# A change to a kernel

A Trainium2 kernel in Tile for eight cores. Each change is traced through the code before it is run; then its result is given, and at the end why.

## The inputs

From the reference program:

~~~python
D_MODEL = 1024
BATCH = 1
SEQ = 512
DEPTH = 2
D_FF = 4 * D_MODEL
EPS = 1e-6
NEG_BIG = -1e30
M_HEADS = 4
M_DIM = D_MODEL // 16
M_WIDTH = M_HEADS * M_DIM
M_CONV = 4
M_CHUNK = 128
A_HEADS = 4
A_DIM = D_MODEL // 16
A_WIDTH = A_HEADS * 2 * A_DIM
ROT_DIM = A_DIM // 4
ROPE_THETA = 500000.0
Q_BLOCK = 128
H_HEADS = 4
H_DK = D_MODEL // 16
H_DV = D_MODEL // 16
H_WIDTH = H_HEADS * H_DV
H_CHUNK = 64
D_MIX = M_WIDTH + A_WIDTH + H_WIDTH
M_COLS = 4 * M_WIDTH + 2 * M_HEADS
A_COLS = 3 * A_WIDTH
H_COLS = 4 * H_WIDTH
D_IN = M_COLS + A_COLS + H_COLS
kernel_name = 'hymba_style_mlstm_diffattn_hgrn2'
_drawn_inputs = setup_float32
def setup_float32(seed: int = 0) -> dict:
    key = jax.random.key(0)
    ks = jax.random.split(key, 20)
    f32 = jnp.float32
    nrm = lambda k, shp, s: jax.random.normal(k, shp, f32) * s
    f_bias = jnp.broadcast_to(jnp.linspace(3.0, 6.0, M_HEADS, dtype=f32), (DEPTH, M_HEADS))
    mlstm_gate_b = jnp.stack([nrm(ks[4], (DEPTH, M_HEADS), 0.1), f_bias + nrm(ks[5], (DEPTH, M_HEADS), 0.1)], axis=1)
    return {
        'x': jax.random.normal(ks[0], (BATCH, SEQ, D_MODEL), f32),
        'norm1_g': 1.0 + nrm(ks[1], (DEPTH, D_MODEL), 0.02),
        'w_in': nrm(ks[2], (DEPTH, D_MODEL, D_IN), D_MODEL ** -0.5),
        'mlstm_conv_w': nrm(ks[3], (DEPTH, M_CONV, 2 * M_WIDTH), M_CONV ** -0.5),
        'mlstm_gate_b': mlstm_gate_b,
        'mlstm_norm_g': 1.0 + nrm(ks[6], (DEPTH, M_DIM), 0.02),
        'diff_q_norm_g': 1.0 + nrm(ks[7], (DEPTH, A_DIM), 0.02),
        'diff_k_norm_g': 1.0 + nrm(ks[8], (DEPTH, A_DIM), 0.02),
        'diff_lambda': nrm(ks[9], (DEPTH, 4, A_DIM), 0.1),
        'diff_subln_g': 1.0 + nrm(ks[10], (DEPTH, 2 * A_DIM), 0.02),
        'hgrn_lb_param': nrm(ks[11], (DEPTH, H_HEADS * H_DK), 1.0),
        'hgrn_norm_g': 1.0 + nrm(ks[12], (DEPTH, H_DV), 0.02),
        'w_out': nrm(ks[13], (DEPTH, D_MIX, D_MODEL), D_MIX ** -0.5),
        'norm2_g': 1.0 + nrm(ks[14], (DEPTH, D_MODEL), 0.02),
        'w_up': nrm(ks[15], (DEPTH, D_MODEL, D_FF), D_MODEL ** -0.5),
        'w_down': nrm(ks[16], (DEPTH, D_FF, D_MODEL), D_FF ** -0.5),
    }
def setup_float32(seed=0):
    import zlib
    import numpy as np
    out = dict(_drawn_inputs(seed))
    spreads = {}
    factors = {'mlstm_norm_g': 8.0,
     'diff_q_norm_g': 4.968,
     'diff_k_norm_g': 4.705,
     'diff_subln_g': 4.471,
     'hgrn_lb_param': 3.101,
     'hgrn_norm_g': 8.0}
    for name, (base, spread) in spreads.items():
        noise = np.random.default_rng([zlib.crc32(name.encode()), seed]).standard_normal(out[name].shape)
        drawn = base * np.exp(spread * noise) if base else spread * noise
        out[name] = __import__('jax').numpy.asarray(drawn.astype(out[name].dtype))
    for name, factor in factors.items():
        out[name] = (out[name] * factor).astype(out[name].dtype)
    return out
def setup_inputs():
    return {k: jnp.asarray(v).astype(jnp.bfloat16) for k, v in setup_float32(0).items()}
~~~

## The kernel

This version passes the check below. Parts that the changes do not touch are left out, as marked.

~~~python
import math
import ml_dtypes
import numpy as np
import concourse.bass as bass
import concourse.tile as tile
from concourse import mybir
AF = mybir.ActivationFunctionType
ALU = mybir.AluOpType
AX = mybir.AxisListType
BF = mybir.dt.bfloat16
F32 = mybir.dt.float32
G8 = [list(range(8))]
T = 512
EPS = 1e-6
DBG = None
LEVELS = [64, 32, 16, 8, 4, 2, 1]
def input_shard_spec():
    c8 = ("core_a", "core_b", "hbm")
    return {
        "w_out": (None, None, c8),
        "w_up": (None, None, c8),
        "w_down": (None, c8, None),
    }
def _consts():
    bf = ml_dtypes.bfloat16
# ... lines 26 to 67 left out
        axis=1,
# ... lines 69 to 71 left out
def kernel(tc, ins, outs):
    nc = tc.nc
    C = _consts()
    pid = nc.partition_id()
    h4 = pid % 4
    def dump(name, ap):
        if DBG is not None:
            shp = list(ap.shape)
            d = nc.dram_tensor("dbg_" + name, shp, ap.dtype)
            DBG.append(("dbg_" + name, shp))
            nc.sync.dma_start(out=d[:] if len(shp) == 2 else d[:, :, :], in_=ap)
    with tc.tile_pool(name="sb", bufs=1) as sb, tc.tile_pool(name="wk", bufs=2) as wk, tc.tile_pool(
        name="ps", bufs=8, space=bass.MemoryType.PSUM
    ) as ps, tc.manual_schedule(engines={mybir.EngineType.PE, mybir.EngineType.SP}):
        nc.scalar.preload_act_table_set("natural_log_exp_and_others")
        def pt(name):
            return ps.tile([128, 512], F32, name=name, tag="b")
        def ptb(name):
            return ps.tile([128, 1024], BF, name=name, tag="b")
        V, S, PE, POOL = nc.vector, nc.scalar, nc.tensor, nc.gpsimd
        def warm(n, p):
            for _ in range(n):
                PE.matmul(p[:], cid[:], filler[:], start=True, stop=True)
        x_ap = ins["x"]
        xin = sb.tile([128, 4, 1024], BF, name="xin", tag="part")
        xo = sb.tile([128, 4, 128], BF, name="xo")
        cid = sb.tile([128, 128], BF, name="cid")
        spg = sb.tile([8, 128], BF, name="spg")
        spo = sb.tile([4, 128], BF, name="spo")
# ... lines 101 to 104 left out
        sp = sb.tile([16, 128], BF, name="sp")
        nc.vector.memset(sp[:], 0.0)
        rowp = sb.tile([1, 768], BF, name="rowp")
        nc.gpsimd.memset(rowp[:], 0.0)
        win = [sb.tile([128, 8, 514], BF, name=f"win{l}") for l in range(2)]
        wo = [sb.tile([128, 8, 128], BF, name=f"wo{l}") for l in range(2)]
        wu = [sb.tile([128, 8, 512], BF, name=f"wu{l}") for l in range(2)]
        wd = [sb.tile([128, 4, 1024], BF, name=f"wd{l}") for l in range(2)]
        cA = sb.tile([128, 384], BF, name="cA")
        cB = sb.tile([128, 17 * 128], BF, name="cB")
        cT = cB[:, 0:2048].bitcast(F32)
        trif = sb.tile([128, 128], F32, name="trif")
# ... lines 117 to 120 left out
        def load_win(l):
            w = ins["w_in"][l].rearrange("(k p) c -> p k c", p=128)
            def piece(dst, base, stride, n):
                nc.sync.dma_start(out=win[l][:, :, dst : dst + n], in_=w[:, :, bass.ds(h4 * stride + base, n)])
            return piece
        def load_win_a(l):
            piece = load_win(l)
            for j in (1, 0, 2):
                piece(128 * j, 1032 + 512 * j, 128, 128)
        def load_win_b(l):
            piece = load_win(l)
            for dst, base in (
                (0, 0), (64, 256), (192, 2824), (256, 768), (320, 3336), (386, 512), (450, 3080),
            ):
                piece(dst, base, 64, 64)
            piece(384, 1024, 1, 1)
            piece(385, 1028, 1, 1)
            piece(128, 2568, 64, 64)
        def load_rest(l):
            woap = ins["w_out"][l]
            nc.sync.dma_start(out=wo[l][:, 0:4, :], in_=woap[256:768, :].rearrange("(s p) c -> p s c", p=128))
            nc.sync.dma_start(out=wo[l][0:64, 4:8, :], in_=woap[0:256, :].rearrange("(s p) c -> p s c", p=64))
            nc.sync.dma_start(out=wo[l][64:128, 4:8, :], in_=woap[768:1024, :].rearrange("(s p) c -> p s c", p=64))
            nc.sync.dma_start(out=wu[l][:], in_=ins["w_up"][l].rearrange("(k p) c -> p k c", p=128))
            nc.sync.dma_start(out=wd[l][:], in_=ins["w_down"][l].rearrange("(k p) c -> p k c", p=128))
        with tc.If(pid < 4) as cmp:
            POOL.memset(win[1][:, :, 384:514], 0.0)
            load_win_a(0)
            nc.sync.dma_start(out=cA[:], in_=cA_d[:, :])
# ... lines 150 to 186 left out
        ones = sb.tile([128, 128], BF, name="ones")
        V.memset(ones[:], 1.0)
        filler = sb.tile([128, 512], BF, name="filler")
        POOL.memset(filler[:], 1.0)
        onesf = sb.tile([128, 128], F32, name="onesf")
        V.memset(onesf[:], 1.0)
        epst = sb.tile([128, 1], F32, name="epst")
        V.memset(epst[:], EPS)
        nrow = sb.tile([1, 512], F32, name="nrow")
        POOL.memset(nrow[:], -1e30)
        scol = sb.tile([128, 1], F32, name="scol")
        V.memset(scol[0:64, :], 1.0)
        V.memset(scol[64:128, :], 0.125)
        zr = sb.tile([128, 4], F32, name="zr")
# ... lines 201 to 203 left out
        gcol = sb.tile([128, 12], F32, name="gcol")
        V.tensor_copy(gcol[:, 0:8], p[:, 0:8])
        identf = sb.tile([128, 128], F32, name="identf")
        V.tensor_copy(identf[:], cid[:])
        sst = sb.tile([128, 4], F32, name="sst0")
        def first_stats(bs):
            for b in bs:
                xsq = wk.tile([128, 1024], BF, name="xsq", tag="xsq", bufs=1)
                S.activation(xsq[:], xin[:, b, :], AF.Square, accum_out=sst[:, b : b + 1])
        def x_tiles(nm):
            return [sb.tile([128, 8, 260], BF, name=f"x{nm}h{h}", tag=f"xall{h}", bufs=2) for h in range(2)]
        def xtok(xa, k, b):
            return xa[b // 2][:, k, 128 * (b % 2) : 128 * (b % 2) + 128]
        xall = x_tiles("0")
        xres = sb.tile([128, 512], F32, name="xres0")
        def first_res():
            p = ptb("xot")
            for b in range(4):
                PE.transpose(p[:, b * 128 : (b + 1) * 128], xo[:, b, :], cid[:])
            PE.transpose(p[:, 512:516], spo[:], cid[0:4, 0:4])
            V.tensor_copy(xres[:], p[:, 0:512])
            V.tensor_copy(gcol[:, 8:12], p[:, 512:516])
        def first_x(xlo=None):
            first_stats((0, 1))
            for k in range(8):
                p = ptb(f"xt{k}")
                g = gcol[:, k : k + 1]
                for b in range(4):
                    PE.transpose(p[:, b * 128 : (b + 1) * 128], xin[:, b, k * 128 : (k + 1) * 128], cid[:])
                for h in range(2):
                    ph = p[:, 256 * h : 256 * h + 256]
                    xh = xall[h][:, k, 0:256]
                    if xlo is not None or k % 4 == 3:
                        S.activation(xh, ph, AF.Copy, scale=g)
                    else:
                        V.tensor_scalar(xh, ph, g, None, op0=ALU.mult)
                    if xlo is not None:
                        V.scalar_tensor_tensor(xlo[h][:, k, :], ph, g, xh, op0=ALU.mult, op1=ALU.subtract)
                if xlo is None and k == 3:
                    first_stats((2,))
            first_stats((2, 3) if xlo is not None else (3,))
        pc = sb.tile([128, 16], F32, name="pc")
        rb = sb.tile([128, 768], F32, name="rb")
        nlam = sb.tile([128, 2], F32, name="nlam")
        dg = sb.tile([128, 2, 4, 128], BF, name="dg")
        def small_cols():
            p = ptb("spt")
            PE.transpose(p[:, 0:16], sp[:], cid[0:16, 0:16])
            V.tensor_copy(pc[:], p[:, 0:16])
        def small_rows(n):
            for a in range(0, n, 512):
                m = min(512, n - a)
                p = pt("rbp")
                PE.matmul(p[:, 0:m], ones[0:1, :], rowp[:, a : a + m], start=True, stop=True)
                S.copy(rb[:, a : a + m], p[:, 0:m])
        def params_a():
# ... lines 260 to 262 left out
            lp = sb.tile([128, 4, 64], F32, name="lp")
            rl = rb[:, 0:512].rearrange("p (a two d) -> p a two d", two=2, d=64)
            POOL.tensor_tensor(lp[:], rl[:, :, 0, :], rl[:, :, 1, :], op=ALU.mult)
            ls = sb.tile([128, 4], F32, name="ls")
            V.tensor_reduce(ls[:], lp[:], axis=AX.X, op=ALU.add)
            S.activation(ls[:], ls[:], AF.Exp)
            for l in range(2):
                V.tensor_tensor(nlam[:, l : l + 1], ls[:, 2 * l + 1 : 2 * l + 2], ls[:, 2 * l : 2 * l + 1], op=ALU.subtract)
                li = 0.8 - 0.6 * math.exp(-0.3 * l)
                V.tensor_scalar(nlam[:, l : l + 1], nlam[:, l : l + 1], -li, None, op0=ALU.add)
                POOL.tensor_scalar(
                    rb[:, 512 + 128 * l : 640 + 128 * l], rb[:, 512 + 128 * l : 640 + 128 * l], 1.0 - li, None, op0=ALU.mult
                )
        def lower_bound(p0, p1, shape, nm):
            mx = sb.tile(shape, F32, name=nm + "mx")
            e = [sb.tile(shape, F32, name=f"{nm}e{i}") for i in range(2)]
            V.tensor_tensor(mx[:], p0, p1, op=ALU.max)
            V.tensor_tensor(e[0][:], p0, mx[:], op=ALU.subtract)
            V.tensor_tensor(e[1][:], p1, mx[:], op=ALU.subtract)
            for i in range(2):
                S.activation(e[i][:], e[i][:], AF.Exp)
            V.tensor_tensor(mx[:], e[0][:], e[1][:], op=ALU.add)
            V.reciprocal(mx[:], mx[:])
            lb = sb.tile(shape, F32, name=nm + "lb")
            V.tensor_tensor(lb[:], e[1][:], mx[:], op=ALU.mult)
            return lb, e[0], mx
        def rstd_act(out, in_, scale, eps=True):
            if eps:
                S.activation(out, in_, AF.Ln, scale=scale, bias=epst[0 : in_.shape[0], :])
            else:
                S.activation(out, in_, AF.Ln, scale=scale)
            S.activation(out, out, AF.Exp, scale=-0.5)
        def rstd_into(r, ss, power, hs=slice(0, 4)):
            S.activation(r[:, hs], ss[:, hs], AF.Ln, scale=1.0 / 1024, bias=epst[:])
            S.activation(r[:, hs], r[:, hs], AF.Exp, scale=power)
        def token_rstd(ss, nm, power):
            r = sb.tile([128, 4], F32, name="tr" + nm, tag="tr")
            rstd_into(r, ss, power)
            return r
        def diag4(cols, nm):
            d = sb.tile([128, 4, 128], F32, name="d4" + nm, tag="d4")
            V.tensor_tensor(
                d[:], identf[:].unsqueeze(1).to_broadcast([128, 4, 128]),
                cols[:].unsqueeze(2).to_broadcast([128, 4, 128]), op=ALU.mult,
            )
            return d[:].rearrange("p b t -> p (b t)")
        def rank_sum(xh, ss, h):
            V.tensor_reduce(
                ss[:, 2 * h : 2 * h + 2], xh[:, :, 256:260].rearrange("p r (a b) -> p b r a", a=2), axis=AX.XY, op=ALU.add
            )
        def project(p, w, c0, xa, h, extra=None):
            hs = slice(256 * h, 256 * h + 256)
            for k in range(8):
                PE.matmul(p[:, hs], w[:, k, c0 : c0 + 128], xa[h][:, k, 0:256], start=k == 0, stop=extra is None and k == 7)
                if extra is not None:
                    PE.matmul(p[:, hs], w[:, k, c0 : c0 + 128], extra[h][:, k, :], start=False, stop=k == 7)
        def project_tok(w, xa, b):
            p = pt("ptok")
            for k in range(8):
                PE.matmul(p[:, 0:322], xtok(xa, k, b), w[:, k, 192:514], start=k == 0, stop=k == 7)
            return p
        def row_cast(p, cols, b0, n):
            r = wk.tile([128, 8], BF, name="rhl", tag="rhl")
            V.tensor_copy(r[:, 0:n], cols[:, b0 : b0 + n])
            V.tensor_tensor(r[:, 4 : 4 + n], cols[:, b0 : b0 + n], r[:, 0:n], op=ALU.subtract)
            for i in range(2):
                d = wk.tile([128, n, 128], BF, name="rd", tag=f"rd{i}")
                V.tensor_tensor(
                    d[:], cid[:].unsqueeze(1).to_broadcast([128, n, 128]),
                    r[:, 4 * i : 4 * i + n].unsqueeze(2).to_broadcast([128, n, 128]), op=ALU.mult,
                )
                PE.matmul(p, ones[:], d[:].rearrange("p b t -> p (b t)"), start=i == 0, stop=i == 1)
        def row_tile(nm):
            return sb.tile([128, 512], F32, name="rs" + nm, tag="rs")
        def row_rstd(rc, rs, h):
            p = pt("prs")
            row_cast(p[:, 0:256], rc, 2 * h, 2)
            S.copy(rs[:, 256 * h : 256 * h + 256], p[:, 0:256])
        def out_t(tok, mixT, h):
            p = ptb("mt")
            for j in range(2):
                PE.transpose(p[:, j * 128 : (j + 1) * 128], tok[:, 2 * h + j, :], cid[:])
            V.tensor_copy(mixT[:, 256 * h : 256 * h + 256], p[:, 0:256])
        def mixer_a(l, xa, sst, tok, mixT, sfx, pre=None):
            w = win[l]
            xlo = None
            if l == 0:
                xlo = [sb.tile([128, 8, 256], BF, name=f"xlo{h}", tag=f"gath{h}") for h in range(2)]
# ... lines 351 to 353 left out
            if l == 0:
                pk, pq = pt("pk"), pt("pq")
                for p_, c0 in ((pk, 128), (pq, 0)):
                    for h in range(2):
                        project(p_, w, c0, xa, h, xlo)
                first_res()
                rc = sb.tile([128, 4], F32, name="rc0a", tag="rc")
                rstd_into(rc, sst, -0.5)
            else:
                (pq, pk), ptoks, rc, _ = pre
                rank_sum(xa[1], sst, 1)
                rstd_into(rc, sst, -0.5, slice(2, 4))
                project(pk, w, 128, xa, 1)
                project(pq, w, 0, xa, 1)
            e4 = sb.tile([128, 4], F32, name="e4" + sfx, tag="Ae4")
            V.tensor_scalar(e4[:], sst[:], EPS / 1024, EPS * EPS, op0=ALU.mult, op1=ALU.add)
            ed = diag4(e4, "a" + sfx)
            if l == 0:
# ... lines 372 to 374 left out
            for j, p_ in ((1, pk), (0, pq)):
                us[j] = wk.tile([128, 512], F32, name="qu", tag="f0", bufs=2)
                S.copy(us[j][:], p_[:])
                sqs[j] = wk.tile([128, 512], BF, name="qsq", tag="qsq", bufs=2)
                S.activation(sqs[j][:], us[j][:], AF.Square)
                pgs[j] = wk.tile([128, 128], F32, name="pg", tag="pg", bufs=2)
                POOL.tensor_scalar(pgs[j][:], perm, g0[j], None, op0=ALU.mult)
            qf = sb.tile([128, 512], F32, name="qf" + sfx, tag="Aqf")
            kf = sb.tile([128, 512], F32, name="kf" + sfx, tag="Akf")
            mk = pt("mk")
            PE.matmul(mk[:], onesf[:], ed, start=True, stop=False)
            rots = {1: pt("rot1")}
            PE.matmul(rots[1][:], pgs[1][:], us[1][:], start=True, stop=True)
            PE.matmul(mk[:], bo, sqs[1][:], start=False, stop=True)
            rk = wk.tile([128, 512], F32, name="qr", tag="f3", bufs=1)
            rstd_act(rk[:], mk[:], 1.0, eps=False)
            rots[0] = pt("rot0")
            PE.matmul(rots[0][:], pgs[0][:], us[0][:], start=True, stop=True)
            mq = pt("mq")
            for b in range(4):
                PE.matmul(mq[:, 2 * b : 2 * b + 2], sqs[0][:, b * 128 : (b + 1) * 128], bo[:, 0:128:64], start=True, stop=True)
            qs = sb.tile([128, 4, 2], F32, name="qs" + sfx, tag="Aqs")
            V.tensor_tensor(
                qs[:], mq[:, 0:8].rearrange("p (b c) -> p b c", c=2), e4[:].unsqueeze(2).to_broadcast([128, 4, 2]), op=ALU.add
            )
            rstd_act(qs[:], qs[:], 1.0, eps=False)
            for j in (1, 0):
                t1 = wk.tile([128, 512], F32, name="t1", tag="f1", bufs=2)
                V.scalar_tensor_tensor(t1[:], us[j][:], g0[j], cosT, op0=ALU.mult, op1=ALU.mult)
                t2 = wk.tile([128, 512], F32, name="t2", tag="f2", bufs=2)
                V.tensor_tensor(t2[:], rots[j][:], sinT, op=ALU.mult)
                V.tensor_tensor((qf, t1)[j][:], t1[:], t2[:], op=ALU.add)
                if j == 1:
                    V.tensor_tensor(kf[:], t1[:], rk[:], op=ALU.mult)
            v = sb.tile([128, 4, 128], BF, name="v" + sfx, tag="Av")
# ... lines 410 to 421 left out
            def scores(i, idle=0):
                n = (i + 1) * 128
                es, dgs = [], []
                for c in range(2):
# ... lines 426 to 430 left out
                    mx = wk.tile([128, 1], F32, name="mx", tag="mx", bufs=8)
                    V.tensor_reduce(mx[:], s[:, 0:n], axis=AX.X, op=ALU.max, negate=True)
                    e = wk.tile([128, 512], BF, name="e", tag="e", bufs=6)
                    sm = wk.tile([128, 1], F32, name="sm", tag="sm", bufs=8)
# ... lines 435 to 438 left out
                    dg = wk.tile([128, 128], BF, name="dgr", tag="dgr", bufs=6)
# ... lines 440 to 446 left out
            def values(i, es, dgs, idle=0):
# ... lines 448 to 454 left out
                at = wk.tile([128, 512], BF, name="at", tag="at")
# ... lines 456 to 462 left out
                osq = wk.tile([128, 128], F32, name="osq", tag="f4")
                ss = wk.tile([128, 1], F32, name="ss", tag="ss")
# ... lines 465 to 478 left out
        def mixer_b(l, xa, sst, tok, mixT, sfx, pre=None):
# ... lines 480 to 482 left out
            def st(shape, dt, nm, **kw):
                return sb.tile(shape, dt, name=nm + sfx, tag="B" + nm, **kw)
            G = st([128, 4, 130], F32, "G")
# ... lines 486 to 488 left out
            AT = st([128, 2, 2, 128], BF, "AT")
# ... lines 490 to 493 left out
            def tok_post(b, p):
                rcb = rc[:, b : b + 1]
                V.tensor_scalar(nrc[:, b : b + 1], rcb, -1.0, None, op0=ALU.mult)
                S.activation(L3[:, b, :], p[:, 0:64], AF.Exp, scale=nrc[:, b : b + 1])
                S.activation(G[:, b, :], p[:, 64:194], AF.Copy, scale=rcb)
            def tok_rest(b, p):
                S.activation(
                    vh[:, b, :, 0:64], p[:, 194:322].rearrange("p (a d) -> p a d", a=2), AF.Copy, scale=rc[:, b : b + 1]
                )
# ... lines 503 to 505 left out
            ld = st([128, 4, 64], F32, "ld")
            def forget(b0, b1):
                bs, n = slice(b0, b1), b1 - b0
                e = L3[:, bs, :]
# ... lines 510 to 534 left out
            V.tensor_copy(lfc[:, 0:1], zr[:, 0:1])
            def gates(b0, b1):
                bs, n = slice(b0, b1), b1 - b0
                V.tensor_tensor(gi[:, bs, :], G[:, bs, 128:130], gb.unsqueeze(1).to_broadcast([128, n, 2]), op=ALU.add)
                fx = gi[:, bs, 1]
                V.scalar_tensor_tensor(ax[:, bs], fx, -1.0, fx, op0=ALU.mult, op1=ALU.max)
                S.activation(ax[:, bs], ax[:, bs], AF.Exp, scale=-1.0)
                S.activation(ax[:, bs], ax[:, bs], AF.Ln, bias=1.0)
                V.scalar_tensor_tensor(lfm[:, bs], fx, 0.0, ax[:, bs], op0=ALU.min, op1=ALU.subtract)
                c0 = max(b0, 1)
                V.tensor_tensor_scan(
                    lfc[:, c0:b1], lfm[:, c0 - 1 : b1 - 1], zr[:, c0:b1], lfc[:, c0 - 1 : c0], op0=ALU.add, op1=ALU.add
                )
            def gate_sum(b0, b1):
                bs = slice(b0, b1)
                pF = pt("pF")
                PE.matmul(pF[:, bs], trif[:], lfm[:, bs], start=True, stop=False)
                PE.matmul(pF[:, bs], onesf[:], lfc[:, bs], start=False, stop=True)
                V.tensor_copy(Fc[:, bs], pF[:, bs])
                V.tensor_tensor(gc[:, bs], gi[:, bs, 0], Fc[:, bs], op=ALU.subtract)
                V.tensor_scalar(gk[:, bs], gc[:, bs], -math.log(32.0), None, op0=ALU.add)
            def gate_max(b0, b1):
                pr = pt("pr")
                for b in range(b0, b1):
                    PE.transpose(pr[0:1, 128 * b : 128 * b + 128], gc[:, b : b + 1], identf[:])
                ts = slice(128 * b0, 128 * b1)
                V.tensor_tensor_scan(
                    mrow[:, ts], pr[0:1, ts], nrow[:, ts], 0.0 if b0 == 0 else mrow[:, 128 * b0 - 1 : 128 * b0], op0=ALU.max, op1=ALU.max
                )
            xqf = wk.tile([128, 2, 256], F32, name="xqf", tag="f2", bufs=2)
            def hgrn_in(h):
                ts = slice(256 * h, 256 * h + 256)
                for a in range(2):
                    ps_ = slice(64 * a, 64 * a + 64)
                    V.tensor_tensor(xqf[64 * h : 64 * h + 64, a, :], pqf[ps_, ts], rs[ps_, ts], op=ALU.mult)
            def conv_in(h):
                V.tensor_tensor(
                    ub[:, 3 + 256 * h : 259 + 256 * h], pm[:, 256 * h : 256 * h + 256], rs[:, 256 * h : 256 * h + 256], op=ALU.mult
                )
            def conv(h):
                for j in range(4):
                    PE.matmul(
                        pcv[:, 256 * h : 256 * h + 256], dg[:, l, j, :], ub[:, j + 256 * h : j + 256 * h + 256], start=j == 0, stop=j == 3
                    )
            sgo = st([128, 4, 64], F32, "sgo")
            sgg = st([128, 4, 64], F32, "sgg")
            def out_gates():
                th = st([128, 4, 128], F32, "th")
                S.activation(th[:], G[:, :, 0:128], AF.Tanh, scale=0.5)
                V.scalar_tensor_tensor(
                    sgo[:], th[:, :, 0:64], 1.0, rb[:, 64 * l : 64 * l + 64].unsqueeze(1).to_broadcast([128, 4, 64]), op0=ALU.add, op1=ALU.mult
                )
                V.scalar_tensor_tensor(sgg[:], th[:, :, 64:128], 1.0, xg[:], op0=ALU.add, op1=ALU.mult)
            if l == 0:
# ... lines 589 to 592 left out
                rc = sb.tile([128, 4], F32, name="rc0b", tag="rc")
# ... lines 594 to 656 left out
            tc_ = wk.tile([128, 512], F32, name="tc", tag="f1", bufs=2)
# ... lines 658 to 663 left out
            tq = wk.tile([128, 2, 256], F32, name="tq", tag="f2", bufs=2)
# ... lines 665 to 674 left out
            E = st([128, 2, 8, 128], BF, "E")
            EC = st([128, 256], BF, "EC")
            def decay(j):
                ea, eb = pt("ea"), pt("eb")
                cols_b = 512 if j == 0 else 1024
                for dst, co in ((ea, 0), (eb, cols_b)):
                    for t_ in (lh, ll):
                        PE.matmul(
                            dst[:], t_[:, j, :, :].rearrange("p h d -> p (h d)"), cB[:, co : co + 512], start=t_ is lh, stop=t_ is ll
                        )
                S.activation(E[:, j, 0:4, :], ea[:].rearrange("p (a t) -> p a t", a=4), AF.Exp)
                S.activation(E[:, j, 4:8, :], eb[:].rearrange("p (a t) -> p a t", a=4), AF.Exp)
            W = []
            def weight(j):
                w_ = sb.tile([128, (4 - j) * 128], F32, name=f"W{j}" + sfx, tag=("rs2", "act", "BW2", "BW3")[j])
                S.activation(w_[:], spot[j], AF.Exp, scale=-1.0, bias=gk[:, j : j + 1])
                W.append(w_)
            Ps = []
            def scores(j):
                n = (4 - j) * 128
                s = pt("pS")
                PE.matmul(s[:, 0:n], kb[:, 128 * j : 128 * j + 128], qk[:, 128 * j :], start=True, stop=True)
                P = st([128, 512], BF, f"P{j}")
                V.tensor_tensor(P[:, 0:n], s[:, 0:n], W[j][:], op=ALU.mult)
                Ps.append(P)
            decay(0)
            ec = pt("ec")
            SUF, INC = cB[:, 896:1024], cB[:, 1408:1536]
# ... lines 703 to 734 left out
            X = st([128, 2, 8, 128], BF, "X")
# ... lines 736 to 744 left out
            XC = st([64, 256], BF, "XC")
            XQ = st([64, 256], BF, "XQ")
            V.tensor_tensor(XC[:], EC[0:64, :], k2[0:64, :], op=ALU.mult)
            V.tensor_tensor(XQ[:], EC[64:128, :], q2[64:128, :], op=ALU.mult)
            def intra(h):
# ... lines 750 to 753 left out
                for j in range(2):
                    PE.matmul(pav[0:64, j, 64:128], X[hs, j, 0, 0:64], X[hs, j, 0, 64:128], start=True, stop=True)
                    for b in (0, 64):
                        PE.matmul(
                            pav[b : b + 32, j, b + 32 : b + 64], X[hs, j, 1, b : b + 32], X[hs, j, 1, b + 32 : b + 64],
                            start=True, stop=True,
                        )
                    for li in range(6):
                        for b in range(0, 128, 32):
                            bs = slice(b, b + 32)
                            if li < 5:
                                a_, b_ = X[hs, j, 2 + li, bs], X[hs, j, 2 + li, bs]
                            else:
                                a_, b_ = kv[hs, j, bs], qv[hs, j, bs]
                            PE.matmul(pdv[bs, j, li, :], a_, b_, start=True, stop=True)
                md = wk.tile([128, 2, 6, 32], BF, name="md", tag="f5", bufs=2)
                V.tensor_tensor(
# ... lines 771 to 773 left out
                cd = wk.tile([128, 2, 32], F32, name="cd", tag="f6", bufs=2)
                V.tensor_reduce(cd[:], md[:].rearrange("p j a t -> p j t a"), axis=AX.X, op=ALU.add)
                for a in range(4):
                    bs = slice(32 * a, 32 * a + 32)
                    (POOL if a % 2 else V).tensor_copy(AT[bs, h, :, bs], cd[bs, :, :])
                S.copy(AT[0:64, h, :, 64:128], pav[0:64, :, 64:128])
                S.copy(AT[0:32, h, :, 32:64], pav[0:32, :, 32:64])
                S.copy(AT[64:96, h, :, 96:128], pav[64:96, :, 96:128])
            OB = st([128, 6, 128], BF, "OB")
            def inter(h):
                hs = slice(64 * h, 64 * h + 64)
                pb = pt("pB")
                PE.matmul(pb[:, 0:128], X[hs, 0, 7, :], X[hs, 1, 7, :], start=True, stop=True)
                S.copy(OB[:, h, :], pb[:, 0:128])
            def cross():
                pb2 = pt("pB2")
                for s in range(2):
                    PE.matmul(pb2[:, 256 * s : 256 * s + 256], XC[:, 128 * s : 128 * s + 128], XQ[:], start=True, stop=True)
                S.copy(OB[:, 2:6, :], pb2[:].rearrange("p (a t) -> p a t", a=4))
            off = {1: [(0, 0)], 2: [(2, 0), (4, 1)], 3: [(1, 2), (3, 0), (5, 1)]}
            def output(h):
                ho = pt("ho")
                for i in (2 * h, 2 * h + 1):
                    terms = [(AT[:, h, i % 2, :], i)] + [(OB[:, o_, :], s) for o_, s in off.get(i, [])]
                    for n, (a_, s) in enumerate(terms):
                        PE.matmul(
                            ho[:, 64 * (i % 2) : 64 * (i % 2) + 64], a_, vh[:, s, 1, 0:64], start=n == 0, stop=n == len(terms) - 1
                        )
                bs = slice(2 * h, 2 * h + 2)
                S.activation(osq[:, 1, bs, :], ho[:, 0:128].rearrange("p (b d) -> p b d", b=2), AF.Square)
                V.tensor_reduce(ss[:, 1, bs], osq[:, 1, bs, :], axis=AX.X, op=ALU.add)
                rstd_act(ss[:, 1, bs], ss[:, 1, bs], 1.0 / 64)
                for j in range(2):
                    b = 2 * h + j
                    V.scalar_tensor_tensor(
                        tok[:, b, 64:128], ho[:, 64 * j : 64 * j + 64], ss[:, 1, b : b + 1], sgg[:, b, :], op0=ALU.mult, op1=ALU.mult
                    )
            mo = pt("mo")
# ... lines 812 to 815 left out
            osq = sb.tile([128, 2, 4, 64], F32, name="osq" + sfx, tag="d4")
            ss = st([128, 2, 4], F32, "ss")
            S.activation(osq[:, 0, :, :], mv[:, :, 0:64], AF.Square)
            dn = st([128, 4], F32, "dn")
            V.scalar_tensor_tensor(dn[:], mv[:, :, 64], -1.0, enm[:], op0=ALU.mult, op1=ALU.max)
            V.tensor_tensor(dn[:], dn[:], mv[:, :, 64], op=ALU.max)
            V.scalar_tensor_tensor(dn[:], dn[:], 64 * EPS, dn[:], op0=ALU.mult, op1=ALU.mult)
            V.tensor_reduce(ss[:, 0, :], osq[:, 0, :, :], axis=AX.X, op=ALU.add)
            V.tensor_tensor(ss[:, 0, :], ss[:, 0, :], dn[:], op=ALU.add)
            inter(0)
            intra(0)
            inter(1)
            cross()
            hm = st([128, 4, 64], F32, "hm")
            rstd_act(ss[:, 0, :], ss[:, 0, :], 1.0 / 64, eps=False)
            for b in range(4):
                S.activation(hm[:, b, :], mv[:, b, 0:64], AF.Copy, scale=ss[:, 0, b : b + 1])
            for h in range(2):
                bs = slice(2 * h, 2 * h + 2)
                POOL.tensor_tensor(tok[:, bs, 0:64], hm[:, bs, :], sgo[:, bs, :], op=ALU.mult)
            intra(1)
            output(0)
            out_t(tok, mixT, 0)
            output(1)
        def gather(cc, sem, dst, src):
            return cc.remote_dma_broadcast_einops(dst[:], src, remote_sem=sem, repeat="R p f -> S p R f")
        def send_x(cc, sem, xr, gain, dst, nm, h):
            xb = sb.tile([128, 260], BF, name=f"xb{nm}{h}", tag=f"xb{h}")
            sq = wk.tile([128, 256], BF, name="sq", tag="sq")
            S.activation(sq[:], xr, AF.Square)
            V.tensor_scalar(xb[:, 0:256], xr, gain, None, op0=ALU.mult)
            p = pt("pss")
            for b in range(2):
                PE.matmul(p[:, b : b + 1], sq[:, b * 128 : (b + 1) * 128], ones[:, 0:1], start=True, stop=True)
            V.tensor_copy(xb[:, 256:258], p[:, 0:2])
            V.tensor_tensor(xb[:, 258:260], p[:, 0:2], xb[:, 256:258], op=ALU.subtract)
            return gather(cc, sem, dst, xb[:])
        lbr, omc = [], []
        pre = None
        for l in range(2):
            mixT = sb.tile([128, 512], BF, name=f"mixT{l}", tag="mixT")
            tok = sb.tile([128, 4, 128], BF, name=f"tok{l}", tag="tok")
            def arm_a():
                mixer_a(l, xall, sst, tok, mixT, f"A{l}", pre)
                if l == 0:
                    load_win_a(1)
            def arm_b():
                with tc.manual_schedule(
                    engines={mybir.EngineType.PE, mybir.EngineType.SP, mybir.EngineType.Activation}
                ):
                    mixer_b(l, xall, sst, tok, mixT, f"B{l}", pre)
                if l == 0:
                    load_win_b(1)
                    lbr.append(lower_bound(rb[:, 256:320], rb[:, 320:384], [128, 64], "lbr")[0])
                    _, e_, r_ = lower_bound(pc[:, 8:9], pc[:, 9:10], [128, 1], "lbc")
                    om = sb.tile([128, 2], F32, name="om")
                    for i, c in ((0, 0.25), (1, -0.25)):
                        V.scalar_tensor_tensor(om[:, i : i + 1], e_[:], c, r_[:], op0=ALU.mult, op1=ALU.mult)
                        omc.append(om[:, i : i + 1])
            with tc.If(pid >= 4) as cmp:
                arm_b()
            with cmp.Else():
                arm_a()
            if l == 0:
                load_rest(1)
            HS = [slice(0, 256), slice(256, 512)]
            xres2 = sb.tile([128, 512], F32, name=f"xres2{l}", tag="xres2")
            mixall = [sb.tile([128, 8, 256], BF, name=f"mixall{l}{h}", tag=f"gath{h}") for h in range(2)]
            x2 = x_tiles(f"m{l}")
            ss2 = sb.tile([128, 4], F32, name=f"ss2{l}", tag="ss2")
            act = sb.tile([128, 4, 512], BF, name=f"act{l}", tag="act")
            part = sb.tile([128, 2, 8, 256], BF, name=f"part{l}", tag="part")
            def up(h, between=lambda m: None):
                rank_sum(x2[h], ss2, h)
                for m in range(4):
                    between(m)
                    p = pt("pup")
                    for k in range(8):
                        PE.matmul(
                            p[:, 0:256], wu[l][:, k, 128 * m : 128 * m + 128], x2[h][:, k, 0:256], start=k == 0, stop=k == 7
                        )
                    r = wk.tile([128, 256], BF, name="r", tag="r")
                    S.activation(r[:], p[:, 0:256], AF.Relu)
                    V.tensor_tensor(act[:, m, HS[h]], r[:], r[:], op=ALU.mult)
            with tc.collective(replica_groups=G8, shared_outs=[t[:] for t in mixall + x2], sems=4) as cc:
                s_ = cc.sems
                def w_out(h, inc):
                    cc.wait_inc(s_[h], inc, acquire=[mixall[h][:]])
                    p = pt("pwo")
                    for k in range(8):
                        PE.matmul(p[:, 0:256], wo[l][:, k, :], mixall[h][:, k, :], start=k == 0, stop=k == 7)
                    V.tensor_tensor(xres2[:, HS[h]], p[:, 0:256], xres[:, HS[h]], op=ALU.add)
                def send_x2(h):
                    return send_x(cc, s_[2 + h], xres2[:, HS[h]], gcol[:, 8 + l : 9 + l], x2[h], f"b{l}", h)
                w_out(0, gather(cc, s_[0], mixall[0], mixT[:, HS[0]]))
                out_t(tok, mixT, 1)
                inc1 = gather(cc, s_[1], mixall[1], mixT[:, HS[1]])
                incx = [send_x2(0)]
                warm(7, pt("idle"))
                cc.wait_inc(s_[2], incx[0], acquire=[x2[0][:]])
                def second_half(m):
                    if m == 1:
                        w_out(1, inc1)
                    elif m == 2:
                        incx.append(send_x2(1))
                up(0, second_half)
                cc.wait_inc(s_[3], incx[1], acquire=[x2[1][:]])
            dump(f"x1{l}", xres2[:])
            def down(h, between=None):
                for m in range(8):
                    if between is not None and m == 5:
                        between()
                    p = pt("pdn")
                    for k in range(4):
                        PE.matmul(
                            p[:, 0:256], wd[l][:, k, 128 * m : 128 * m + 128], act[:, k, HS[h]], start=k == 0, stop=k == 3
                        )
                    if m % 2 == 0:
# ... lines 934 to 936 left out
            def reduce(h, out):
                p = pt("psum")
                for k in range(8):
                    PE.matmul(p[:, 0:256], cid[:], prt[h][:, k, :], start=k == 0, stop=k == 7)
                y = wk.tile([128, 256], F32, name="y", tag="y")
                V.tensor_tensor(y[:], p[:, 0:256], rs2[:, HS[h]], op=ALU.mult)
                V.tensor_tensor(out, y[:], xres2[:, HS[h]], op=ALU.add)
            prt = [sb.tile([128, 8, 256], BF, name=f"prt{l}{h}", tag=f"gath{h}") for h in range(2)]
            if l == 0:
                xres = sb.tile([128, 512], F32, name=f"xresn{l}", tag="xresn")
                xall = x_tiles(f"n{l}")
                sst = sb.tile([128, 4], F32, name="sst1")
                dsts = xall
            else:
                fin = [
                    t[:].rearrange("p r f -> p (r f)")[:, 0:2048].rearrange("p (b d) -> p b d", b=2) for t in x_tiles("fin")
                ]
                dsts = fin
            with tc.collective(replica_groups=G8, shared_outs=[t[:] for t in prt] + [t[:] if l == 0 else t for t in dsts], sems=4) as cc:
                s_ = cc.sems
                def exchange(h):
                    return cc.remote_dma_broadcast_einops(prt[h][:], part[:, h, :, :], remote_sem=s_[h], rearrange="R p S f -> S p R f")
                incf = {}
                def finish(h):
                    if l == 0:
                        reduce(h, xres[:, HS[h]])
                        def send():
                            incf[h] = send_x(cc, s_[2 + h], xres[:, HS[h]], gcol[:, 11:12], xall[h], f"c{l}", h)
                        return send
                    xb = sb.tile([128, 256], BF, name=f"xf{h}", tag=f"xb{h}")
                    reduce(h, xb[:])
                    def send():
                        p = ptb("pfin")
                        for b in range(2):
                            PE.transpose(p[:, b * 128 : (b + 1) * 128], xb[:, b * 128 : (b + 1) * 128], cid[:])
                        fo = sb.tile([128, 2, 128], BF, name=f"fo{h}")
                        V.tensor_copy(fo[:], p[:, 0:256].rearrange("p (b d) -> p b d", b=2))
                        incf[h] = cc.remote_dma_broadcast_einops(
                            fin[h], fo[:], remote_sem=s_[2 + h], repeat="R p b d -> S p b (R d)"
                        )
                    return send
                def first_half():
                    rank_sum(xall[0], sst, 0)
                    rc = sb.tile([128, 4], F32, name="rc1", tag="rc")
                    rstd_into(rc, sst, -0.5, slice(0, 2))
                    pf = [pt("pre0"), pt("pre1")]
                    for i in range(2):
                        project(pf[i], win[1], 128 * i, xall, 0)
                    return pf, [], rc, row_tile("1")
                down(0)
                inc0 = exchange(0)
                up(1)
                prs = pt("prs2")
                row_cast(prs[:], token_rstd(ss2, f"m{l}", -1.0), 0, 4)
                rs2 = sb.tile([128, 512], F32, name=f"rs2{l}", tag="rs2")
                S.copy(rs2[:], prs[:])
                cc.wait_inc(s_[0], inc0, acquire=[prt[0][:]])
                down(1, finish(0))
                inc1 = exchange(1)
                cc.wait_inc(s_[2], incf[0], acquire=[dsts[0][:] if l == 0 else dsts[0]])
                if l == 0:
                    pre = first_half()
                else:
                    nc.sync.dma_start(out=outs[0][0, 0:256, :].rearrange("(b p) d -> p b d", p=128), in_=fin[0])
                cc.wait_inc(s_[1], inc1, acquire=[prt[1][:]])
                finish(1)()
                if l == 0:
                    row_rstd(pre[2], pre[3], 0)
                    for b in range(2):
                        pre[1].append(project_tok(win[1], xall, b))
                cc.wait_inc(s_[3], incf[1], acquire=[dsts[1][:] if l == 0 else dsts[1]])
            if l == 0:
                dump(f"x2{l}", xres[:])
            else:
                nc.sync.dma_start(out=outs[0][0, 256:512, :].rearrange("(b p) d -> p b d", p=128), in_=fin[1])
~~~

## The check

Each version is built for the chip and then run in the instruction-level simulator with its race detector on. The run must end, and the outputs must be finite and agree with the reference within bounds. A version can fail by a data race, a semaphore race, a deadlock, NaN or inf, wrong values, a read of memory that it has not written, or a refusal by the build. The simulator fills memory that was never written with NaN and refuses most reads of bytes that still belong to an earlier tile. Tile gives a tile its slot at its first write; tiles of one tag take their slots in the order in which the code first writes them, while other ready work may be reordered; a deadlock over slots is found when the kernel is built.

## Change 1, to the kernel above

~~~diff
--- before.py
+++ after.py
@@ -210,8 +210,10 @@
             for b in bs:
                 xsq = wk.tile([128, 1024], BF, name="xsq", tag="xsq", bufs=1)
                 S.activation(xsq[:], xin[:, b, :], AF.Square, accum_out=sst[:, b : b + 1])
-        def x_tiles(nm):
-            return [sb.tile([128, 8, 260], BF, name=f"x{nm}h{h}", tag=f"xall{h}", bufs=2) for h in range(2)]
+        def x_tiles(nm, extra=(4, 4)):
+            return [
+                sb.tile([128, 8, 256 + extra[h]], BF, name=f"x{nm}h{h}", tag=f"xall{h}", bufs=2) for h in range(2)
+            ]
         def xtok(xa, k, b):
             return xa[b // 2][:, k, 128 * (b % 2) : 128 * (b % 2) + 128]
         xall = x_tiles("0")
@@ -307,8 +309,9 @@
             )
             return d[:].rearrange("p b t -> p (b t)")
         def rank_sum(xh, ss, h):
+            n = (xh.shape[2] - 256) // 2
             V.tensor_reduce(
-                ss[:, 2 * h : 2 * h + 2], xh[:, :, 256:260].rearrange("p r (a b) -> p b r a", a=2), axis=AX.XY, op=ALU.add
+                ss[:, 2 * h + 2 - n : 2 * h + 2], xh[:, :, 256:].bitcast(F32).rearrange("p r b -> p b r"), axis=AX.X, op=ALU.add
             )
         def project(p, w, c0, xa, h, extra=None):
             hs = slice(256 * h, 256 * h + 256)
@@ -326,7 +329,7 @@
             V.tensor_copy(r[:, 0:n], cols[:, b0 : b0 + n])
             V.tensor_tensor(r[:, 4 : 4 + n], cols[:, b0 : b0 + n], r[:, 0:n], op=ALU.subtract)
             for i in range(2):
-                d = wk.tile([128, n, 128], BF, name="rd", tag=f"rd{i}")
+                d = wk.tile([128, n, 128], BF, name="rd", tag=f"rd{i}", bufs=1)
                 V.tensor_tensor(
                     d[:], cid[:].unsqueeze(1).to_broadcast([128, n, 128]),
                     r[:, 4 * i : 4 * i + n].unsqueeze(2).to_broadcast([128, n, 128]), op=ALU.mult,
@@ -839,21 +842,23 @@
             output(1)
         def gather(cc, sem, dst, src):
             return cc.remote_dma_broadcast_einops(dst[:], src, remote_sem=sem, repeat="R p f -> S p R f")
+        def squares(p, xr, b0):
+            sq = wk.tile([128, 256], BF, name="sq", tag="sq")
+            S.activation(sq[:], xr, AF.Square)
+            for b in range(2):
+                PE.matmul(p[:, b0 + b : b0 + b + 1], sq[:, b * 128 : (b + 1) * 128], ones[:, 0:1], start=True, stop=True)
         def send_x(cc, sem, xr, gain, dst, nm, h):
             xb = sb.tile([128, 260], BF, name=f"xb{nm}{h}", tag=f"xb{h}")
-            sq = wk.tile([128, 256], BF, name="sq", tag="sq")
-            S.activation(sq[:], xr, AF.Square)
+            p = pt("pss")
+            squares(p, xr, 0)
             V.tensor_scalar(xb[:, 0:256], xr, gain, None, op0=ALU.mult)
-            p = pt("pss")
-            for b in range(2):
-                PE.matmul(p[:, b : b + 1], sq[:, b * 128 : (b + 1) * 128], ones[:, 0:1], start=True, stop=True)
-            V.tensor_copy(xb[:, 256:258], p[:, 0:2])
-            V.tensor_tensor(xb[:, 258:260], p[:, 0:2], xb[:, 256:258], op=ALU.subtract)
+            V.tensor_copy(xb[:, 256:260].bitcast(F32), p[:, 0:2])
             return gather(cc, sem, dst, xb[:])
         lbr, omc = [], []
         pre = None
         for l in range(2):
             mixT = sb.tile([128, 512], BF, name=f"mixT{l}", tag="mixT")
+            xg2 = sb.tile([128, 512], F32, name=f"xg2{l}", tag="xg2")
             tok = sb.tile([128, 4, 128], BF, name=f"tok{l}", tag="tok")
             def arm_a():
                 mixer_a(l, xall, sst, tok, mixT, f"A{l}", pre)
@@ -880,13 +885,15 @@
                 load_rest(1)
             HS = [slice(0, 256), slice(256, 512)]
             xres2 = sb.tile([128, 512], F32, name=f"xres2{l}", tag="xres2")
+            POOL.tensor_scalar(xg2[:], xres[:], gcol[:, 8 + l : 9 + l], None, op0=ALU.mult)
             mixall = [sb.tile([128, 8, 256], BF, name=f"mixall{l}{h}", tag=f"gath{h}") for h in range(2)]
-            x2 = x_tiles(f"m{l}")
+            x2 = x_tiles(f"m{l}", (0, 8))
             ss2 = sb.tile([128, 4], F32, name=f"ss2{l}", tag="ss2")
             act = sb.tile([128, 4, 512], BF, name=f"act{l}", tag="act")
             part = sb.tile([128, 2, 8, 256], BF, name=f"part{l}", tag="part")
             def up(h, between=lambda m: None):
-                rank_sum(x2[h], ss2, h)
+                if h == 1:
+                    rank_sum(x2[1], ss2, 1)
                 for m in range(4):
                     between(m)
                     p = pt("pup")
@@ -904,20 +911,29 @@
                     p = pt("pwo")
                     for k in range(8):
                         PE.matmul(p[:, 0:256], wo[l][:, k, :], mixall[h][:, k, :], start=k == 0, stop=k == 7)
+                    xb = sb.tile([128, 256 + 8 * h], BF, name=f"xb{l}{h}", tag=f"xb{h}")
+                    V.scalar_tensor_tensor(
+                        xb[:, 0:256], p[:, 0:256], gcol[:, 8 + l : 9 + l], xg2[:, HS[h]], op0=ALU.mult, op1=ALU.add
+                    )
                     V.tensor_tensor(xres2[:, HS[h]], p[:, 0:256], xres[:, HS[h]], op=ALU.add)
-                def send_x2(h):
-                    return send_x(cc, s_[2 + h], xres2[:, HS[h]], gcol[:, 8 + l : 9 + l], x2[h], f"b{l}", h)
-                w_out(0, gather(cc, s_[0], mixall[0], mixT[:, HS[0]]))
+                    return xb
+                xb0 = w_out(0, gather(cc, s_[0], mixall[0], mixT[:, HS[0]]))
+                incx = [gather(cc, s_[2], x2[0], xb0[:])]
                 out_t(tok, mixT, 1)
                 inc1 = gather(cc, s_[1], mixall[1], mixT[:, HS[1]])
-                incx = [send_x2(0)]
                 warm(7, pt("idle"))
                 cc.wait_inc(s_[2], incx[0], acquire=[x2[0][:]])
+                state = []
                 def second_half(m):
                     if m == 1:
-                        w_out(1, inc1)
+                        state.append(w_out(1, inc1))
                     elif m == 2:
-                        incx.append(send_x2(1))
+                        xb = state[0]
+                        p = pt("pss")
+                        for h in range(2):
+                            squares(p, xres2[:, HS[h]], 2 * h)
+                        V.tensor_copy(xb[:, 256:264].bitcast(F32), p[:, 0:4])
+                        incx.append(gather(cc, s_[3], x2[1], xb[:]))
                 up(0, second_half)
                 cc.wait_inc(s_[3], incx[1], acquire=[x2[1][:]])
             dump(f"x1{l}", xres2[:])
~~~

### Trace

1. The diff, hunk by hunk.
 - `x_tiles` gains `extra`: a tile is `[128, 8, 256 + extra[h]]` BF, tag `xall{h}`, two slots.
 - `rank_sum` derives `n` from the width, reads the tail columns as F32, and writes `ss[:, 2h+2-n : 2h+2]`.
 - `row_cast`: tags `rd0` and `rd1` go from 2 slots to 1.
 - `squares` is split out of `send_x`. The tail of `xb` becomes two F32 values written by one copy, replacing the hi/lo bf16 pair.
 - New `xg2`, `[128, 512]` F32, tag `xg2`, written by POOL from `xres` and `gcol`.
 - x2 widths become 256 (h=0) and 264 (h=1). `up` calls `rank_sum` for h=1 only.
 - `w_out` builds `xb` itself. `send_x2` goes away. The send of x2[0] moves ahead of `out_t(tok, mixT, 1)` and the mixall[1] gather. The squares for all four token blocks are taken at m=2 and travel with x2[1].

2. Tail indices. xall is 260 wide, so n = (260-256)//2 = 2. With h=0 the output is `ss[:, 0:2]`; with h=1 it is `ss[:, 2:4]`, the columns written before. x2[1] is 264 wide: n = 4 with h=1 gives `ss[:, 0:4]`. The input is `xh[:, :, 256:]`, [128,8,4] or [128,8,8] in bf16, and as F32 [128,8,2] or [128,8,4]. Row steps of 260 and 264 bf16 become 130 and 132 F32, both whole. The tail starts at byte 512 of a row, and rows are 520 or 528 bytes, so every F32 is 4-byte aligned, as the Trainium skill's SBUF page asks of an operand. After `p r b -> p b r`, the X axis is the 8 ranks and the output is [128, n]. Dim 0 remains the partition. These shapes agree.

3. Are all tail bytes written before the sum reads them? In `send_x`, `xb` is [128, 260]: columns 0:256 by `V.tensor_scalar`, 256:260 by `V.tensor_copy(xb[:, 256:260].bitcast(F32), p[:, 0:2])`. In `w_out(1)`, `xb` is [128, 264]: 0:256 by `scalar_tensor_tensor`, 256:264 by the copy of `p[:, 0:4]`. `w_out(0)` makes a 256-wide `xb` with no tail, sent to a 256-wide x2[0] that nobody sums. The source of each gather is full, and its width equals the destination's: 256/256, 264/264, 260/260. Layer 0's first xall has an unwritten tail, but its statistics come from `first_stats` with `accum_out`, and `project` and `xtok` stop at column 256.

4. Could F32 bits carried in a bf16 tile be damaged? The low half of an F32 can look like a bf16 NaN. The gather has equal dtypes on both sides, so no cast takes place, and no arithmetic reads the tail as bf16: `project`, `xtok` and `up` read `0:256`, and `rank_sum` reads it through the F32 view. The constants already travel this way: `cT = cB[:, 0:2048].bitcast(F32)` reads F32 out of a BF tile. The sum now receives the exact F32 where hi+lo came before, so precision does not fall.

5. Who needs `ss2[:, 0:2]` now that `up(0)` omits `rank_sum`? The printed reader is `token_rstd(ss2, f"m{l}", -1.0)`, placed after `up(1)`, whose first act is `rank_sum(x2[1], ss2, 1)` over all four columns. x2[1] was acquired by `cc.wait_inc(s_[3], incx[1], acquire=[x2[1][:]])` at the end of the first collective. Column order: `squares(p, xres2[:, HS[h]], 2 * h)` writes columns 0,1 for blocks 0,1 and 2,3 for blocks 2,3, matching token order.

6. PSUM in the four-column bank. Each of four matmuls has start and stop. A later start clears written-bits over the bank but not data (the Trainium skill's PSUM page), and none of these columns accumulates afterwards, so columns 0 to 2 keep their values until the copy. The copy reads 0:4 only, all written. TensorE writes and the VectorE read share one tile, which Tile orders.

7. `w_out` operands: `p[:, 0:256]` is the only PSUM tensor input; `gcol` is a [128,1] pointer scalar and `xg2` is in SBUF. It yields p·g + xres·g, equal up to rounding to the former (p + xres)·g. The output is BF in SBUF. `xres2` is still written from the same `p`. Both readers are on VectorE.

8. `xg2`: `POOL.tensor_scalar` reads `xres` and `gcol`, both SBUF F32, so GpSimd touches no PSUM. Is `gcol[:, 8 + l]` written? `first_res` writes `gcol[:, 8:12]` together with `xres`; arm A calls it in print. Arm B's layer-0 opening is partly left out, and the former `send_x2` and `w_out` needed the same column and the same `xres` at a place after the arms, so no new producer is required. At l=1 `xres` is `xresn`, both halves written by `reduce`. The tile is declared ahead of the arms but first written after them. In layer 1 its single slot waits for layer 0's two `w_out` reads, long past.

9. Send order. Per core: gather mixall[0] on s0; wait s0, `w_out(0)`; gather x2[0] on s2; transposes; gather mixall[1] on s1; wait s2; `up(0)` at m=0; at m=1 wait s1 and `w_out(1)`; at m=2 gather x2[1] on s3; m=3; wait s3. Can a cycle form between cores? x2[0] needs only s0, which needs only every core's first gather. mixall[1] needs `tok`, from the arm, and a queue position behind x2[0], which depends on nothing later. Wait s2 comes after both sends. Wait s1 needs all second gathers, issued before wait s2 on each core. No cycle.

10. Semaphores: four sems, one increment source each, four waits, each taking its own gather's returned value. Removing `send_x2` removes no wait; `incx[0]` and `incx[1]` keep theirs. `state[0]` is filled at m=1 and used at m=2, since `up` calls `between(m)` in order. x2[0] may now arrive before mixall[1], but these are different tiles and both stand in `shared_outs`.

11. Reuse of `xb{h}`: in layer 0 `w_out`'s xb0 is followed by `send_x`'s xb0 in the next collective, the same sequence as the old pair, with sizes 256 and 260; xb1 has 264 and 260. The earlier remote read of the slot has a tracked reader, and the wait on that exchange lies between. `sq` holds two slots; two calls at m=2 take both, each released by PE matmuls in program order.

12. Single-slot `rd0`/`rd1`: the next `row_cast` write by VectorE waits for the previous call's matmul. PE runs in code order, so that matmul precedes and does not depend on the later write. Inside one call the two tiles have different tags. It costs a stall, not a cycle. In `prs2` (n=4) the tile is 1024 bytes; with n=2 it is 512 and shares the slot.

13. Space. `xg2` adds 2048 bytes; two `xall1` slots grow from 4160 to 4224, adding 128; `xb1` grows from 520 to 528 bytes. The `rd` tags give back 2 × 1024 = 2048. Net growth is about 136 bytes per partition. The total cannot be formed because tile declarations are left out, so only a small risk stays.

14. PE order near the removal: after `w_out(0)` come `out_t`, the warm matmuls, then `up(0)`; the old `pss` matmuls there are gone together with their copy. At m=2 the squares wait on ScalarE, which waits on `xres2` from m=1. This can hold the `up` matmuls of m=2 and m=3 behind the squares, which is a stall, not a cycle.

15. Weighing. No step ends in a fault. The riskiest new access is the F32 read of x2[1]'s tail giving all four sums; `V.tensor_copy(xb[:, 256:264].bitcast(F32), p[:, 0:4])` and the wait on s_[3] close it. What remains open is the space left for about 136 bytes and the builder's acceptance of a three-dimensional bitcast. The forecast is that the version passes.

Verdict before the run: it passes the check (chance of passing: 86 in 100).

### Result

The version produced NaN or inf.

~~~text
concourse.bass_interp.WorkerFailure: Worker process crashed during simulation: 2 (exit code 1), 3 (exit code 1), 4 (exit code 1), 5 (exit code 1), 6 (exit code 1), 8 (exit code 1)
Worker 2 raised bass_rust.NonfiniteError: xb01_1348 has 3 nan elements, 0.00887784090909091%
(The other workers' errors are in this exception's `raised`, and on stderr.)
~~~

## Trying a fix

Worker 2 names `xb01_1348`: layer 0, h=1, the `[128, 264]` tile of `w_out`. The others' errors are cut. 3 of 128 x 264 = 33792 elements is the printed percentage. At m=2, `V.tensor_copy(xb[:, 256:264].bitcast(F32), p[:, 0:4])` stores 512 F32 sums per core; their low halves are arbitrary bits, and read as bf16 about one in 256 is NaN, two expected. Unwritten columns would hold at least 128. The gather of `xb[:]` reads BF, so step 4's assurance about equal dtypes fails. The change's F32 tail set this off. While the gather reads BF, the tail must hold finite bf16 numbers: the rounded sums, then their remainders, in the same width. `send_x` has the same slip, and `rank_sum` must add both parts.

~~~diff
--- before.py
+++ after.py
@@ -312,5 +312,5 @@
             n = (xh.shape[2] - 256) // 2
             V.tensor_reduce(
-                ss[:, 2 * h + 2 - n : 2 * h + 2], xh[:, :, 256:].bitcast(F32).rearrange("p r b -> p b r"), axis=AX.X, op=ALU.add
+                ss[:, 2 * h + 2 - n : 2 * h + 2], xh[:, :, 256:].rearrange("p r (a b) -> p b r a", a=2), axis=AX.XY, op=ALU.add
             )
         def project(p, w, c0, xa, h, extra=None):
@@ -853,5 +853,6 @@
             squares(p, xr, 0)
             V.tensor_scalar(xb[:, 0:256], xr, gain, None, op0=ALU.mult)
-            V.tensor_copy(xb[:, 256:260].bitcast(F32), p[:, 0:2])
+            V.tensor_copy(xb[:, 256:258], p[:, 0:2])
+            V.tensor_tensor(xb[:, 258:260], p[:, 0:2], xb[:, 256:258], op=ALU.subtract)
             return gather(cc, sem, dst, xb[:])
         lbr, omc = [], []
@@ -933,5 +934,6 @@
                         for h in range(2):
                             squares(p, xres2[:, HS[h]], 2 * h)
-                        V.tensor_copy(xb[:, 256:264].bitcast(F32), p[:, 0:4])
+                        V.tensor_copy(xb[:, 256:260], p[:, 0:4])
+                        V.tensor_tensor(xb[:, 260:264], p[:, 0:4], xb[:, 256:260], op=ALU.subtract)
                         incx.append(gather(cc, s_[3], x2[1], xb[:]))
                 up(0, second_half)
~~~

Every tail element becomes a finite bf16 value. Widths 260 and 264 give b=2 and b=4 with a=2, so the reduction yields two and four sums in the same `ss` columns. Rounded part plus remainder was the passing version's precision. Tile sizes and semaphores stay; the build already accepted the space. Each added subtraction takes one PSUM input. The remaining risk is a later fault hidden behind the NaN, in the reordered sends or layer 1, which looks small. Chance of passing: 90 in 100.

The patched version passed the check.

The run confirms that the tails of rounded sums and remainders pass with the early send and the four-column sum kept; the patched version was not run on a chip. The patch cures the NaN patterns and gives up the exact F32 tail and its single copy. As the sums come out right on a chip in either form, the patch meets the simulator's NaN test and mends no wrong value. No run tested the `send_x` hunk alone, but the patched `rank_sum` sums its tails too and needs it. The try's sentence that step 4's assurance about equal dtypes fails goes too far: the dtypes are equal and nothing is cast, and only the conclusion that the tail is therefore safe under the check fails. That the gather is the access that tripped the check is a reading: the message names the tile, not an instruction.

## Why change 1 failed

The message points to the rule: its percentage counts bf16 elements, so the tile was tested for NaN in its own dtype. Every slot that the tested access reads as bf16 must then be finite by itself, even where an F32 view wrote it. Before the change the tail held finite bf16 numbers, `xb[:, 256:258]` and the remainder in `xb[:, 258:260]`, so no slot carried raw mantissa bits.

On a chip only the checker objects: the gather has one dtype on both sides, matmuls read `0:256`, and `rank_sum` reads the tail as F32.

The trace in hindsight. Step 4 saw that the low half can look like a bf16 NaN, and its facts hold: nothing is cast, and no arithmetic reads the tail as bf16. Its gap is that it treated NaN as a concern only where a cast or arithmetic happens, although the check lists NaN or inf as a failure of its own beside wrong values. Counting the low halves before the run would have shown the risk.

Its precedent, `cT = cB[:, 0:2048].bitcast(F32)`, prints only a view; how those bytes arrive is left out, so it supported nothing.

Step 10's "one increment source each" is false: all eight senders push to each semaphore. Step 9 placed the waits as if they held the queue; `cc.wait_inc` executes nothing by default and holds accesses to the acquired buffers. Step 11 leans on the same wait for the slot of `xb{h}` and speaks of a remote read, but a `repeat=` broadcast is a push from this core's own source, and the wait holds `x2[h]`, not that slot. None of these changes the outcome. Step 15 named the deciding copy as one of the lines that close the risk.

To carry over. When a change packs F32 values into a bf16 tile through a bitcast and a send or another access then reads them as bf16, check what each half reads as in that dtype: the low half can be NaN to this simulator. Storing each sum as a rounded bf16 value and a bf16 remainder keeps every element finite in the same width.
